# A change to a kernel

A Trainium2 kernel in Tile. Each change is traced through the code before it is run; then its result is given, and at the end why.

## The inputs

From the reference program:

~~~python
D_MODEL = 1024
BATCH = 1
SEQ = 512
DEPTH = 1
CHUNK = 64
Q_BLOCK = 128
N_META = 16
SB_HEADS = 8
SB_HEAD_DIM = 64
GLA_HEADS = 4
GLA_HEAD_DK = 128
GLA_HEAD_DV = 256
GATE_RANK = 16
GATE_TAU = 16.0
D_FF = 2816
CONV_W = 3
N_BRANCHES = 2
EPS = 1e-6
SB_WIDTH = SB_HEADS * SB_HEAD_DIM
GLA_K_WIDTH = GLA_HEADS * GLA_HEAD_DK
GLA_V_WIDTH = GLA_HEADS * GLA_HEAD_DV
IN_WIDTHS = (SB_WIDTH, SB_WIDTH, SB_WIDTH, GLA_K_WIDTH, GLA_K_WIDTH, GLA_V_WIDTH, GLA_V_WIDTH, GATE_RANK, N_BRANCHES * D_MODEL)
IN_TOTAL = 3 * SB_WIDTH + 2 * GLA_K_WIDTH + 2 * GLA_V_WIDTH + GATE_RANK + N_BRANCHES * D_MODEL
kernel_name = "hybrid_stickbreak_gla_convffn_block"
_drawn_inputs = setup_inputs
def setup_inputs(seed: int = 0) -> dict:
    key = jax.random.key(seed)
    ks = jax.random.split(key, 20)
    f32 = jnp.float32
    def nrm(k, shape, scale):
        return jax.random.normal(k, shape, f32) * scale
    def gain(k, n):
        return 1.0 + 0.02 * jax.random.normal(k, (DEPTH, n), f32)
    return {
        "x": nrm(ks[0], (BATCH, SEQ, D_MODEL), 1.0),
        "meta_tokens": nrm(ks[1], (N_META, D_MODEL), 1.0),
        "norm_mix_pre": gain(ks[2], D_MODEL),
        "w_in": nrm(ks[3], (DEPTH, D_MODEL, IN_TOTAL), D_MODEL ** -0.5),
        "w_gk_up": nrm(ks[4], (DEPTH, GATE_RANK, GLA_K_WIDTH), GATE_RANK ** -0.5),
        "b_gk": nrm(ks[5], (DEPTH, GLA_K_WIDTH), 0.1),
        "gla_head_norm": gain(ks[6], GLA_HEAD_DV),
        "w_sb_out": nrm(ks[7], (DEPTH, SB_WIDTH, D_MODEL), SB_WIDTH ** -0.5),
        "w_gla_out": nrm(ks[8], (DEPTH, GLA_V_WIDTH, D_MODEL), GLA_V_WIDTH ** -0.5),
        "w_o": nrm(ks[9], (DEPTH, D_MODEL, D_MODEL), D_MODEL ** -0.5),
        "norm_mix_post": gain(ks[10], D_MODEL),
        "norm_ffn_pre": gain(ks[11], D_MODEL),
        "w_ffn_up": nrm(ks[12], (DEPTH, D_MODEL, D_FF), D_MODEL ** -0.5),
        "w_ffn_gate": nrm(ks[13], (DEPTH, D_MODEL, D_FF), D_MODEL ** -0.5),
        "conv_w": nrm(ks[14], (DEPTH, CONV_W, D_FF), CONV_W ** -0.5),
        "conv_b": nrm(ks[15], (DEPTH, D_FF), 0.02),
        "w_ffn_down": nrm(ks[16], (DEPTH, D_FF, D_MODEL), D_FF ** -0.5),
        "norm_ffn_post": gain(ks[17], D_MODEL),
    }
def setup_inputs(seed=0):
    import zlib
    import numpy as np
    out = dict(_drawn_inputs(seed))
    spreads = {}
    factors = {'gla_head_norm': 4.892,
     'norm_mix_post': 3.547,
     'norm_ffn_pre': 3.407,
     'conv_b': 4.79,
     'norm_ffn_post': 4.973}
    for name, (base, spread) in spreads.items():
        noise = np.random.default_rng([zlib.crc32(name.encode()), seed]).standard_normal(out[name].shape)
        drawn = base * np.exp(spread * noise) if base else spread * noise
        out[name] = __import__('jax').numpy.asarray(drawn.astype(out[name].dtype))
    for name, factor in factors.items():
        out[name] = (out[name] * factor).astype(out[name].dtype)
    return out
~~~

## The kernel

This version passes the check below. Parts that the changes do not touch are left out, as marked.

~~~python
import math
from contextlib import ExitStack
import concourse.bass as bass
import concourse.tile as tile
from concourse import mybir
from concourse.masks import make_identity
from concourse._compat import with_exitstack
F32 = mybir.dt.float32
F32R = mybir.dt.float32r
I32 = mybir.dt.int32
AF = mybir.ActivationFunctionType
ALU = mybir.AluOpType
PSUM = bass.MemoryType.PSUM
P = 128
D = 1024
KT = D // P
NM = 16
SEQ = 512
T = NM + SEQ
SPLIT = 272
T0 = 14
TQ = T - T0
ALL = ((0, SPLIT), (SPLIT, T))
LATE = ((T0, SPLIT), (SPLIT, T))
OUTS = ((0, SPLIT - T0), (SPLIT - T0, TQ))
FFNS = ((0, 256), (256, TQ))
SBH, SBD = 8, 64
GH, GK, GV = 4, 128, 256
RANK = 16
FF = 2816
FT = FF // P
EPS = 1e-6
SET_LN_EXP = 6
C_SBQ, C_SBK, C_SBV = 0, 512, 1024
C_GQ, C_GK, C_GV, C_GR, C_LR = 1536, 2048, 2560, 3584, 4608
C_MSB, C_MGLA = 4624, 5648
CHUNKS = [(0, 128), (128, 128), (256, 128), (384, 128), (512, 16)]
WARM = 6
EASY = 4
EARLY = 3
WIDE, LEVELS = (64, 32), (16, 8, 4, 2, 1)
KB, QB = 32, 16
@with_exitstack
def block_kernel(ctx: ExitStack, tc: tile.TileContext, x, meta_tokens, norm_mix_pre, w_in, w_gk_up, b_gk,
# ... lines 45 to 53 left out
    psm = ctx.enter_context(tc.tile_pool(name="psm", bufs=2, space=PSUM))
    pss = ctx.enter_context(tc.tile_pool(name="pss", bufs=2, space=PSUM))
    cst = ctx.enter_context(tc.tile_pool(name="cst", bufs=1))
    wp = ctx.enter_context(tc.tile_pool(name="wp", bufs=3))
    def mmt(name):
        return psm.tile([P, 1024], F32, tag="mm", name=name)
    def pst(name, tag="s"):
        return pss.tile([P, 512], F32, tag=tag, name=name)
    def f32(ap):
        return ap.bitcast(F32)
    last_raw = [None]
    def load_w(src, nk, name, hi_out=None, lo_out=None, lo_eng=pool, into=None):
        ncol = src.shape[-1]
        raw = wp.tile([P, nk, ncol], F32, tag="raw", name=f"raw_{name}")
        sp.dma_start(raw, src)
        last_raw[0] = raw
        if hi_out is None:
            hi_out = (into or wp).tile([P, nk, ncol], F32R, tag="wh", name=f"wh_{name}", bufs=2)
            lo_out = (into or wp).tile([P, nk, ncol], F32R, tag="wl", name=f"wl_{name}", bufs=2)
        act.copy(hi_out, raw)
        if lo_eng is None:
            return raw, hi_out, lo_out
        lo_eng.tensor_tensor(out=lo_out, in0=raw, in1=f32(hi_out), op=ALU.subtract)
        return hi_out, lo_out
    def cols(w, c0, n=P):
        return w[:, c0 : c0 + n].rearrange("(k p) m -> p k m", p=P)
    def wrows(w, k0, nk, c0, c1):
        return w[k0 * P : (k0 + nk) * P, c0:c1].rearrange("(k p) m -> p k m", p=P)
    last_pr = [None]
    def proj(w, xh, xl, segs, name, apart=False, only=None, pt=None, by_part=False):
        wh, wl = w
        nk, m = wh.shape[1], wh.shape[2]
        (l0, l1), (_, l2) = segs
# ... lines 87 to 93 left out
        for grp in ([[s] for s in segs] if apart else [segs]):
            for n, (k, a, b) in enumerate(steps):
                for dst, lo, hi in grp:
                    last_pr[0] = pe.matmul(dst, a[:, k, :], b[:, k, lo:hi], start=n == 0, stop=n == len(steps) - 1)
        return pt if begins else pt[:m, 512 - l1 + l0 : 512 + l2 - l1]
    last_exp = [None]
    last_r = [None]
    def rstd_of(pl, ss, n, name, between=None, rest=None):
        shp = list(ss.shape)
        r0 = pl.tile(shp, F32, tag=f"rs_r{shp[1]}", name=f"r0_{name}")
        act.activation(r0, ss, AF.Ln, scale=1.0 / n, bias=rest[0] if rest else epst[: shp[0]])
        last_exp[0] = act.activation(r0, r0, AF.Exp, scale=-0.5)
        v = pl.tile(shp, F32, tag=f"rs_v{shp[1]}", name=f"v_{name}")
# ... lines 107 to 109 left out
        a = pl.tile(shp, F32, tag=f"rs_a{shp[1]}", name=f"a_{name}")
# ... lines 111 to 117 left out
    last_low = [None]
    def split(hi, lo, src):
        act.copy(hi, src)
        last_low[0] = dve.tensor_tensor(out=lo, in0=src, in1=f32(hi), op=ALU.subtract)
    def split_v(hi, lo, src):
        dve.tensor_copy(hi, src)
        return dve.tensor_tensor(out=lo, in0=src, in1=f32(hi), op=ALU.subtract)
    def tables(n):
        return act.add_instruction(mybir.InstLoadActFuncSet(
            act_func_set_id=n, name=nc.get_next_instruction_name(), engine=mybir.EngineType.Activation, ins=[], outs=[]))
    def sigmoid(pl, x, m, nm, bufs=1, tag="lse", out=None):
        e = pl.tile(list(x.shape), F32, tag=tag, name=f"lse{nm}", bufs=bufs)
# ... lines 130 to 134 left out
        if m is not None:
            dve.tensor_tensor(out=e, in0=m, in1=e, op=ALU.subtract)
        else:
            dve.scalar_tensor_tensor(out=e, in0=x, scalar=0.0, in1=e, op0=ALU.min, op1=ALU.subtract)
        out = e if out is None else out
        act.activation(out, e, AF.Exp)
        return out
    epst = cst.tile([P, 1], F32, name="epst")
    dve.memset(epst, EPS)
    tables(SET_LN_EXP)
    ident = cst.tile([P, P], F32, name="ident")
    make_identity(nc, ident)
    p00 = ExitStack()
    p0c = p00.enter_context(tc.tile_pool(name="p0c", bufs=1, side="right"))
    tri = cst.tile([P, P], F32R, name="tri")
    neg1 = cst.tile([P, P], F32R, name="neg1")
    ucum = cst.tile([P, P], F32, name="ucum")
    tmpc = p0c.tile([P, P], F32, name="tmpc")
    pool.memset(tmpc, -1.0)
    pool.tensor_copy(neg1, tmpc)
    pool.affine_select(out=tmpc, in_=tmpc, compare_op=ALU.is_ge, fill=0.0, base=0, pattern=[[-1, P]], channel_multiplier=1)
    pool.tensor_copy(tri, tmpc)
    pool.memset(ucum, 1.0 / 16.0)
    pool.affine_select(out=ucum, in_=ucum, compare_op=ALU.is_ge, fill=0.0, base=0, pattern=[[1, P]], channel_multiplier=-1)
    ghT = cst.tile([P, 2], F32, name="ghT")
    cw = cst.tile([P, 4, FT], F32, name="cw")
    p1 = ExitStack()
    ph = p1.enter_context(tc.tile_pool(name="ph", bufs=1))
    hnh = ph.tile([P, KT, T], F32R, name="hnh")
    hnl = ph.tile([P, KT, T], F32R, name="hnl")
    gT = cst.tile([P, KT], F32, name="gT")
    g1T = cst.tile([P, KT], F32, name="g1T")
    g2T = cst.tile([P, KT], F32, name="g2T")
    mT = cst.tile([P, NM - T0, KT], F32, name="mT")
    last_yg = [None]
    last_hi = [None]
    def split_g(pl, hi, lo, src, g, nm, lo_eng=dve):
        y = pl.tile([P, *src.shape[1:]], F32, tag="yg", name=f"yg{nm}", bufs=4)
        last_yg[0] = dve.tensor_tensor(out=y, in0=src, in1=g.unsqueeze(2).broadcast_to(list(src.shape)), op=ALU.mult)
        last_hi[0] = act.copy(hi, y)
        return lo_eng.tensor_tensor(out=lo, in0=y, in1=f32(hi), op=ALU.subtract)
    with tc.tile_pool(name="p0", bufs=2, side="right") as p0:
        xts = {i: p0.tile([P, D], F32, name=f"xt{i}", bufs=1) for i in range(1, 5)}
        xm = p0.tile([P, P], F32, name="xm", bufs=1)
        g8 = p0.tile([KT, P], F32, name="g8", bufs=1)
        for i in (1, 2):
            sp.dma_start(xts[i], x[(i - 1) * P : i * P, :])
        sp.dma_start(g8, norm_mix_pre[0].rearrange("(k p) -> k p", p=P))
        sp.dma_start(xm, meta_tokens.rearrange("t (k p) -> (t k) p", p=P))
        def warm(n, nm):
            tp = pst(f"warm{nm}", "z")
            for _ in range(n):
                pe.matmul(tp[:, :P], ident, ident, start=True, stop=True)
        warm(10, 0)
        tp = pst("g")
        pe.transpose(tp[:, :KT], g8, ident[:KT, :KT])
        act.copy(gT, tp[:, :KT])
        same = p0.tile([P, P], F32, name="same", bufs=1)
        pool.memset(same, 1.0)
        sv = same.rearrange("p (t k) -> p t k", k=KT)
        pool.affine_select(out=sv, in_=sv, compare_op=ALU.is_ge, fill=0.0, base=0, pattern=[[-KT, NM], [0, KT]], channel_multiplier=1)
        sel = pool.affine_select(out=sv, in_=sv, compare_op=ALU.is_ge, fill=0.0, base=KT - 1, pattern=[[KT, NM], [0, KT]], channel_multiplier=-1)
        def stats(i, after=None):
            xt = xts.get(i, xm)
            junk = p0.tile([P, D], F32, tag="junk", name=f"junk{i}", bufs=1)
            ss = p0.tile([P, 1], F32, tag="ss", name=f"ss{i}")
            with tc.issue_after(after.ins) if after else ExitStack():
                act.activation(junk[:, : xt.shape[1]], xt, AF.Square, accum_out=ss)
            if not i:
                tp = pst("ssm")
                pe.matmul(tp[:, :1], same, ss, start=True, stop=True)
                ss = tp[:, :1]
            return rstd_of(p0, ss, D, f"in{i}")
        def scaled(xt, r, eng):
            if eng is act:
                return act.mul(xt, xt, r)
            return eng.tensor_scalar(out=xt, in0=xt, scalar1=r, scalar2=None, op0=ALU.mult)
        def turned(i, r):
            for b in range(2):
                scaled(xts[i][:, 512 * b : 512 * b + 512], r, SC[i][b])
            tps = []
            for b in range(2):
                tps.append(pst(f"tp{i}_{b}", "sz"[i % 2]))
                for k in range(4):
                    c = (4 * b + k) * P
                    with tc.issue_after(last_pr[0].ins) if i > 2 else ExitStack():
                        last_tp[0] = pe.transpose(tps[b][:, k * P : (k + 1) * P], xts[i][:, c : c + P], ident)
            return tps
        def parted(i, b, tp):
            t, ks = slice(NM + (i - 1) * P, NM + i * P), slice(4 * b, 4 * b + 4)
            return split_g(p0, hnh[:, ks, t], hnl[:, ks, t], tp.rearrange("p (k t) -> p k t", k=4), gT[:, ks], f"{i}_{b}", LO[i][b])
        last_tp = [None]
        SC = {1: (dve, dve), 2: (act, dve), 3: (dve, dve), 4: (act, act)}
        LO = {1: (pool, pool), 2: (dve, pool), 3: (dve, pool), 4: (dve, pool)}
        first = {}
        d1 = stats(1)
        d2 = stats(2, last_exp[0])
        t1 = turned(1, d1)
        parted(1, 0, t1[0])
        d0 = stats(0, last_exp[0])
        r0 = last_r[0]
        t2 = turned(2, d2)
        with tc.issue_after(last_exp[0].ins):
            raw, *first["k"] = load_w(cols(w_in, C_GK), KT, "gk0", lo_eng=None)
        xs = scaled(xm, d0, act)
        tp = pst("tpm")
        last_tp[0] = pe.transpose(tp[:, :P], xm, ident)
        with tc.issue_after(xs.ins):
            parted(1, 1, t1[1])
        parted(2, 0, t2[0])
        with tc.issue_after(r0.ins):
            low2 = parted(2, 1, t2[1])
        split_g(p0, hnh[:, :, :NM], hnl[:, :, :NM], tp[:, :P].rearrange("p (t k) -> p k t", k=KT), gT, "m")
        hi2 = last_hi[0]
        with tc.issue_after(last_yg[0].ins):
            dve.tensor_tensor(out=first["k"][1], in0=raw, in1=f32(first["k"][0]), op=ALU.subtract)
        for i in (3, 4):
            sp.dma_start(xts[i], x[(i - 1) * P : i * P, :])
        rlr = cst.tile([P, KT, RANK], F32, name="rlr")
        sp.dma_start(rlr, cols(w_in, C_LR, RANK))
        with tc.issue_after(last_tp[0].ins):
            warm(WARM, 1)
        first["pt"] = proj(first["k"], hnh, hnl, ALL, "gk0", only=[0], by_part=True)
        d3 = stats(3, hi2)
        d4 = stats(4, last_exp[0])
        for i, d in ((3, d3), (4, d4)):
            for b, tp in enumerate(turned(i, d)):
                low4 = parted(i, b, tp)
        cr = p0.tile([FT, 4, P], F32, name="cr", bufs=1)
        sp.dma_start(cr[:, 0:3, :], conv_w.rearrange("r (m p) -> m r p", p=P))
        sp.dma_start(cr[:, 3, :], conv_b[0].rearrange("(m p) -> m p", p=P))
        small = []
        for t, src in ((ghT, gla_head_norm[0]), (g1T, norm_mix_post[0]), (g2T, norm_ffn_pre[0]), (mT, meta_tokens[T0:, :])):
            n = src.shape[0] // P if len(src.shape) == 1 else src.shape[0] * KT
            r = p0.tile([n, P], F32, name=f"small{len(small)}", bufs=1)
            sp.dma_start(r, src.rearrange("(k p) -> k p" if len(src.shape) == 1 else "t (k p) -> (t k) p", p=P))
            small.append((t, r, n))
        with tc.issue_after(last_tp[0].ins):
            tp = pst("cwt")
            for r in range(4):
# ... lines 275 to 285 left out
    p00.close()
    p2 = ExitStack()
    po_ = p2.enter_context(tc.tile_pool(name="po_", bufs=1, side="right"))
    oh = po_.tile([P, 8, TQ], F32R, name="oh")
    ol = po_.tile([P, 8, TQ], F32R, name="ol")
    pst_ = p2.enter_context(tc.tile_pool(name="stg", bufs=1, side="right"))
    def sb_proj(j):
        r = []
        for nm, c0 in (("k", C_SBK), ("q", C_SBQ), ("v", C_SBV)):
            t = pst_.tile([P, T], F32, tag=nm, name=f"raw_{nm}{j}")
            act.copy(t, proj(load_w(cols(w_in, c0 + j * P), KT, f"s{nm}{j}"), hnh, hnl, ALL, f"s{nm}{j}"))
            r.append(t)
        return r
    with ExitStack() as pgs:
        pgc = pgs.enter_context(tc.tile_pool(name="pgc", bufs=1))
        mk = {}
        for h in LEVELS:
            with tc.issue_after(low4.ins) if h < EASY else ExitStack():
                w = pgc.tile([P, 64], F32, tag="mw", name=f"mw{h}", bufs=2)
# ... lines 305 to 310 left out
                m = pgc.tile([P, QB], F32, name=f"mk{h}")
                with tc.issue_after(last_yg[0].ins):
                    dve.tensor_reduce(out=m, in_=w.rearrange("p (r i) -> p i r", i=QB), op=ALU.add, axis=mybir.AxisListType.X)
                mk[h] = m
        mkd = pgc.tile([P, KB], F32, name="mkd")
        with tc.issue_after(last_yg[0].ins):
            dve.tensor_reduce(out=mkd, in_=ident.rearrange("p (r i) -> p i r", i=KB), op=ALU.add, axis=mybir.AxisListType.X)
        G = pgc.tile([P, 5, 512], F32, name="G")
        with tc.tile_pool(name="plr", bufs=2) as plr:
            wst = plr.tile([P, KT, 48], F32R, name="wst", bufs=1)
            pool.memset(f32(wst), 0.0)
            with tc.issue_after(last_exp[0].ins):
                act.copy(wst[:, :, 0:RANK], rlr)
            wst_lo = pool.tensor_tensor(out=wst[:, :, 32 : 32 + RANK], in0=rlr, in1=f32(wst[:, :, 0:RANK]), op=ALU.subtract)
            with tc.issue_after(last_exp[0].ins), tc.issue_after(wst_lo.ins):
                first["q"] = load_w(cols(w_in, C_GQ), KT, "gq0")
            wg = plr.tile([P, 512], F32R, name="wg", bufs=1)
            pool.memset(f32(wg), 0.0)
            rwg = plr.tile([RANK, 512], F32, name="rwg", bufs=1)
            sp.dma_start(rwg, w_gk_up)
            with tc.issue_after(last_yg[0].ins):
                for q in (0, 32, 96):
                    dve.tensor_copy(wg[q : q + RANK, :], rwg)
                dve.tensor_tensor(out=wg[64 : 64 + RANK, :], in0=rwg, in1=f32(wg[0:RANK, :]), op=ALU.subtract)
            bbc = plr.tile([P, 512], F32, name="bbc", bufs=1)
            sp.dma_start(bbc, b_gk[0].partition_broadcast(P))
            gst = plr.tile([P, T], F32R, name="gst", bufs=1)
            pool.memset(f32(gst), 0.0)
            for lo, hi in ALL:
                lr = pst(f"lr{lo}", "z")[:, : hi - lo]
                for k in range(KT):
                    for b, xx in enumerate((hnh, hnl)):
                        last_lr = pe.matmul(lr[:48], wst[:, k, :], xx[:, k, lo:hi], start=k == 0 and b == 0, stop=k == KT - 1 and b == 1)
                if not lo:
                    first["lr"] = last_lr
                act.copy(gst[0:RANK, lo:hi], lr[0:RANK])
                act.copy(gst[64 : 64 + RANK, lo:hi], lr[0:RANK])
                act.copy(gst[96 : 96 + RANK, lo:hi], lr[32 : 32 + RANK])
                dve.tensor_tensor(out=gst[32 : 32 + RANK, lo:hi], in0=lr[0:RANK], in1=f32(gst[0:RANK, lo:hi]), op=ALU.subtract)
            for c, (t, n) in enumerate(CHUNKS):
                pc = pst(f"pg{c}", "sz"[c % 2])
                pe.matmul(pc[:n], gst[:, t : t + n], wg, start=True, stop=True)
                X = plr.tile([P, 512], F32, tag="X", name=f"X{c}", bufs=5)
                dve.tensor_tensor(out=X[:n], in0=pc[:n], in1=bbc[:n], op=ALU.add)
                e = plr.tile([P, 512], F32, tag="e", name=f"e{c}", bufs=5)
                act.activation(e[:n], X[:n], AF.Abs)
                act.activation(e[:n], e[:n], AF.Exp, scale=-1.0)
                act.activation(e[:n], e[:n], AF.Ln, bias=1.0)
                dve.scalar_tensor_tensor(out=G[:n, c, :], in0=X[:n], scalar=0.0, in1=e[:n], op0=ALU.min, op1=ALU.subtract)
        def gla_proj(h):
            r = []
            for nm, c0, sc in (("k", C_GK + h * P, 1.0), ("q", C_GQ + h * P, GK ** -0.5)):
                w = first[nm] if h == 0 else load_w(cols(w_in, c0), KT, f"g{nm}{h}")
                if h == 0 and nm == "k":
                    pt = first["pt"]
                    proj(w, hnh, hnl, ALL, f"g{nm}{h}", only=[1], pt=pt)
                    pt = pt[:, 512 - 272 : 768]
                else:
                    with tc.issue_after(first["lr"].ins) if h == 0 else ExitStack():
                        pt = proj(w, hnh, hnl, ALL, f"g{nm}{h}", apart=h == 0)
                t = pgc.tile([P, T], F32, tag=f"g{nm}", name=f"g{nm}{h}", bufs=2)
                act.mul(t, pt, sc)
                r.append(t)
            vT = pgc.tile([P, 2, T], F32, tag="gv", name=f"gv{h}", bufs=2)
            for u in range(2):
                pt = proj(load_w(cols(w_in, C_GV + (2 * h + u) * P), KT, f"gv{h}_{u}", lo_eng=pool if h or u else dve), hnh, hnl, ALL, f"gv{h}_{u}")
                act.copy(vT[:, u, :], pt)
            return (*r, vT)
        pg = pgs.enter_context(tc.tile_pool(name="pg", bufs=1))
        kts = [pg.tile([P, T], F32, name=f"kt{i}") for i in range(2)]
        for kt in kts:
            pool.memset(kt, 0.0)
        def gla(h, k, q, vT):
# ... lines 384 to 386 left out
            cum = pg.tile([P, T], F32, tag="cum", name=f"cum{h}", bufs=1)
            act.copy(cum, pt[:, :T])
            attT = pg.tile([P, T], F32, tag="attT", name=f"attT{h}", bufs=1)
            pool.memset(attT, 0.0)
            near = pg.tile([P, 5, KB], F32, tag="near", name=f"near{h}", bufs=1)
# ... lines 392 to 400 left out
            def factors(lv, n, kt):
                nb = n // (2 * lv)
                cv = cum[:, :n].rearrange("p (b l) -> p b l", l=2 * lv)
                Dt = pg.tile([P, T], F32, tag="D", name=f"D{h}_{lv}", bufs=2)
                dv = Dt[:, :n].rearrange("p (b l) -> p b l", l=2 * lv)
                dve.tensor_tensor(out=dv, in0=cv, in1=cv[:, :, lv - 1 : lv].broadcast_to([P, nb, 2 * lv]), op=ALU.subtract)
                act.activation(dv[:, :, lv:], dv[:, :, lv:], AF.Exp)
                act.activation(dv[:, :, :lv], dv[:, :, :lv], AF.Exp, scale=-1.0)
                qt = pg.tile([P, 264], F32, tag="qt", name=f"qt{h}_{lv}", bufs=2)
# ... lines 410 to 417 left out
            for lv in WIDE:
                kt = kts[lv == 32]
                qt = factors(lv, 512, kt)
                pl = pst(f"pl{h}_{lv}", "z")
                for b in range(4 * 64 // lv):
                    c, r = divmod(b * lv, 64)
                    pe.matmul(pl[2 * r : 2 * r + lv, c * lv : c * lv + lv], kt[:, 2 * lv * b : 2 * lv * b + lv],
                              qt[:, b * lv : b * lv + lv], start=True, stop=True, skip_group_check=True)
                for r in range(0, 128, 2 * lv):
                    act.copy(av[r : r + lv, :, r + lv : r + 2 * lv], pl[r : r + lv, : 4 * lv].rearrange("p (c t) -> p c t", c=4))
            for i, lv in enumerate(LEVELS):
                n = 512 if lv >= 16 else T
                kt = kts[i % 2]
                qt = factors(lv, n, kt)
                pl = pst(f"pl{h}_{lv}", "z")
                some = blocks if n == T else blocks[:16]
                for c, r, t, kn in some:
                    pe.matmul(pl[r : r + kn, c * QB : c * QB + kn // 2], kt[:, t : t + kn], qt[:, t // 2 : (t + kn) // 2],
                              start=True, stop=True, skip_group_check=True)
                for rows, c, kn in ((P, slice(0, 4), KB), (16, slice(4, 5), 16)):
# ... lines 438 to 441 left out
                    dve.copy_predicated(near[:rows, c, :kn].rearrange("p c (b l) -> p c b l", l=2 * lv)[:, :, :, lv:],
                                        m.unsqueeze(1).broadcast_to([rows, nc_, nb, lv]),
                                        pl[:rows, c.start * QB : c.stop * QB].rearrange("p (c t) -> p c t", t=QB)[:, :, : kn // 2]
                                        .rearrange("p c (b l) -> p c b l", l=lv))
            for r in range(0, P, KB):
                act.copy(av[r : r + KB, :, r : r + KB], near[r : r + KB, 0:4, :])
            act.copy(attT[:16, 512:T], near[:16, 4, :16])
            ah = pg.tile([P, T], F32R, tag="ah", name=f"ah{h}", bufs=1)
            al = pg.tile([P, T], F32R, tag="al", name=f"al{h}", bufs=1)
            split(ah, al, attT)
            vh = pg.tile([P, 5, GV], F32R, tag="vh", name=f"vh{h}", bufs=1)
            vl = pg.tile([P, 5, GV], F32R, tag="vl", name=f"vl{h}", bufs=1)
# ... lines 454 to 462 left out
            eq = pg.tile([P, T], F32, tag="D", name=f"eq{h}", bufs=2)
            act.activation(eq[:, P:], cum[:, P:], AF.Exp)
            dve.tensor_tensor(out=eq[:, P:], in0=eq[:, P:], in1=q[:, P:], op=ALU.mult)
            qh = pg.tile([P, T - P], F32R, tag="qh", name=f"qh{h}", bufs=1)
            ql = pg.tile([P, T - P], F32R, tag="ql", name=f"ql{h}", bufs=1)
            split(qh, ql, eq[:, P:])
            el = pg.tile([P, 4], F32, tag="el", name=f"el{h}", bufs=2)
            cc = cum[:, :512].rearrange("p (c t) -> p c t", c=4)
            act.activation(el.unsqueeze(2), cc[:, :, P - 1 : P], AF.Exp)
            kd = pg.tile([P, T], F32, tag="D", name=f"kd{h}", bufs=2)
            kdv = kd[:, :512].rearrange("p (c t) -> p c t", c=4)
            dve.tensor_tensor(out=kdv, in0=cc, in1=cc[:, :, P - 1 : P].broadcast_to([P, 4, P]), op=ALU.subtract)
            act.activation(kd[:, :512], kd[:, :512], AF.Exp, scale=-1.0)
            dve.tensor_tensor(out=kd[:, :512], in0=kd[:, :512], in1=k[:, :512], op=ALU.mult)
# ... lines 477 to 479 left out
            kh = pg.tile([P, 512], F32R, tag="kh", name=f"kh{h}", bufs=1)
            kl = pg.tile([P, 512], F32R, tag="kl", name=f"kl{h}", bufs=1)
            split(kh, kl, tp)
            ob = pg.tile([P, 5, GV], F32, tag="ob", name=f"ob{h}", bufs=1)
            ss = pg.tile([P, 5], F32, tag="ss", name=f"gss{h}", bufs=2)
            dve.memset(ss, 1.0)
            junk = pg.tile([P, GV], F32, tag="gj", name=f"gj{h}", bufs=1)
            S = None
            for c, (t, n) in enumerate(CHUNKS):
# ... lines 489 to 497 left out
                if c < 4:
# ... lines 499 to 502 left out
                    Sn = pg.tile([P, GV], F32, tag="S", name=f"S{h}_{c}", bufs=2)
# ... lines 504 to 507 left out
                    S = Sn
                    Sh = pg.tile([P, GV], F32R, tag="Sh", name=f"Sh{h}_{c}", bufs=2)
                    Sl = pg.tile([P, GV], F32R, tag="Sl", name=f"Sl{h}_{c}", bufs=2)
# ... lines 511 to 514 left out
            sr = pg.tile([P, 2, TQ], F32, tag="sr", name=f"sr{h}", bufs=2)
            for u in (2 * h, 2 * h + 1):
                pt = proj(load_w(cols(w_in, C_GR + u * P), KT, f"gr{u}"), hnh, hnl, LATE, f"gr{u}")
                v = sr[:, u - 2 * h, :]
                act.copy(v, pt)
                e = sigmoid(pg, v, None, f"r{u}")
                dve.scalar_tensor_tensor(out=v, in0=v, scalar=ghT[:, u - 2 * h : u - 2 * h + 1], in1=e, op0=ALU.mult, op1=ALU.mult)
            for c0, ncs in ((0, 2), (2, 2), (4, 1)):
# ... lines 523 to 527 left out
                t, e = CHUNKS[c0][0], CHUNKS[c0 + ncs - 1][0] + CHUNKS[c0 + ncs - 1][1]
                lo = max(t, T0)
                d = (slice(None), slice(2 * h, 2 * h + 2), slice(lo - T0, e - T0))
                g = pg.tile([P, 2, 256], F32, tag="gated", name=f"gated{h}_{c0}", bufs=1)[:, :, : e - lo]
                dve.tensor_tensor(out=g, in0=tp.rearrange("p (u t) -> p u t", u=2)[:, :, lo - t : e - t], in1=sr[:, :, lo - T0 : e - T0], op=ALU.mult)
                split(oh[d], ol[d], g)
        kqv = gla_proj(0)
# ... lines 535 to 537 left out
    pm = p1.enter_context(tc.tile_pool(name="pm", bufs=1))
    sbh = pm.tile([P, 4, T], F32R, name="sbh")
    sbl = pm.tile([P, 4, T], F32R, name="sbl")
    tg = pm.tile([P, 8, TQ], F32, name="tg")
    with tc.tile_pool(name="pa", bufs=1) as pa:
        last_v = [None]
        def sb_parts(j, k, q, v):
            ks = pa.tile([P, 2, T], F32R, tag="ks", name=f"ks{j}")
            qh = pa.tile([P, 2, T], F32R, tag="qh", name=f"qh{j}")
            ql = pa.tile([P, 2, T], F32R, tag="ql", name=f"ql{j}")
            sc = SBD ** -0.5
            for hd in range(2):
                o, n = slice(64 * hd, 64 * hd + 64), slice(64 - 64 * hd, 128 - 64 * hd)
                act.copy(ks[o, hd, :], k[o])
                with tc.issue_after(last_v[0].ins) if j == 2 else ExitStack():
                    dve.tensor_tensor(out=ks[n, hd, :], in0=k[o], in1=f32(ks[o, hd, :]), op=ALU.subtract)
                act.mul(qh[o, hd, :], q[o], sc)
                dve.scalar_tensor_tensor(out=ql[o, hd, :], in0=q[o], scalar=sc, in1=f32(qh[o, hd, :]), op0=ALU.mult, op1=ALU.subtract)
                act.copy(qh[n, hd, :], f32(qh[o, hd, :]))
                dve.tensor_copy(ql[n, hd, :], f32(ql[o, hd, :]))
            vs = pa.tile([P, 5, 2, P], F32R, tag="vs", name=f"vs{j}")
            for c0, ncs, rows in ((0, 4, P), (4, 1, 16)):
# ... lines 560 to 563 left out
                split(vs[:rows, c0 : c0 + ncs, :, 0:64], vs[:rows, c0 : c0 + ncs, :, 64:128], tv)
            return ks, qh, ql, vs
        def logits(dst, w, hd, ks, qs, st):
            for i in range(2):
                pe.matmul(dst, w[0][:, hd, ks], w[1 + i][:, hd, qs], start=st and i == 0, stop=False, skip_group_check=True)
        def softplus(z, n, rows, nm, i):
            e = pa.tile([P, 512], F32, tag="e", name=f"e{nm}", bufs=2)
            act.activation(e[:rows, :n], z, AF.Abs)
            act.activation(e[:rows, :n], e[:rows, :n], AF.Exp, scale=-1.0)
            act.activation(e[:rows, :n], e[:rows, :n], AF.Ln, bias=1.0)
            v = pa.tile([P, 512], F32, tag="v", name=f"v{nm}", bufs=2)
            dve.scalar_tensor_tensor(out=v[:rows, :n], in0=z, scalar=0.0, in1=e[:rows, :n], op0=ALU.max, op1=ALU.add)
            return v
        def strict(ap, base, pattern):
            pool.affine_select(out=ap, in_=ap, compare_op=ALU.is_ge, fill=0.0, base=base, pattern=pattern, channel_multiplier=-1)
        def parts(src, tag, nm, rows, n, shape, bufs=1):
            hi = pa.tile(shape, F32R, tag=tag + "h", name=f"{tag}h{nm}", bufs=bufs)
            lo = pa.tile(shape, F32R, tag=tag + "l", name=f"{tag}l{nm}", bufs=bufs)
            last_v[0] = split_v(hi[:rows, :n], lo[:rows, :n], src)
            return hi, lo
        def two(dst, lhs, hl, c1):
            for i in range(2):
                pe.matmul(dst, lhs, hl[i][c1], start=False, stop=False, skip_group_check=True)
        def weights(z, rows, n, nm, masks, tag, bufs, later=()):
            w = pa.tile([P, 512], F32, tag="w", name=f"w{nm}", bufs=2)
            act.activation(w[:rows, :n], z, AF.Exp)
            masks(w)
            for c, f in later:
                dve.tensor_tensor(out=w[:rows, c], in0=w[:rows, c], in1=f, op=ALU.mult)
            return parts(w[:rows, :n], tag, nm, rows, n, [P, n], bufs)
        def passed(nm, vp, rows, n, cs, tag):
            s = pst(f"s{nm}")[:, :n]
            for i in range(2):
                pe.matmul(s, neg1[:rows, :], vp[i][:rows, cs], start=i == 0, stop=i == 1)
            e = pa.tile([P, n], F32, tag=f"E{tag}", name=f"E{nm}")
            act.activation(e, s, AF.Exp)
            return e
        def sb(j, ks, qh, ql, vs):
            qk = (ks, qh, ql)
            S = slice
            o32 = pa.tile([P, T], F32, tag="o32", name=f"o32_{j}")
# ... lines 605 to 623 left out
            def mask3(w):
                w = w[:, :288].rearrange("p (h t) -> p h t", h=2)
                strict(w[:, :, :P], -1, [[0, 2], [1, P]])
                dve.tensor_tensor(out=w[:, :, P:], in0=w[:, :, P:], in1=e4, op=ALU.mult)
# ... lines 628 to 634 left out
            def add_halves(hd, src, t0, n):
                lo = pa.tile([64, 512], F32, tag="lo", name=f"lo{j}_{hd}_{t0}")
                act.copy(lo[:, :n], src[64:128])
                dve.tensor_tensor(out=o32[64 * hd : 64 * hd + 64, t0 : t0 + n], in0=src[0:64], in1=lo[:, :n], op=ALU.add)
            for hd in range(2):
                add_halves(hd, pm16[:, 16 * hd : 16 * hd + 16], 0, 16)
            for hd in range(2):
                wts = []
                e = e3[:, hd, :]
                for i in (2, 1, 0):
                    t = max(i * P, NM)
                    n = T - t
                    nm = f"{i}{j}_{hd}"
# ... lines 648 to 661 left out
                po = pst(f"po{j}_{hd}")
                ops = [(t - NM, vs[:, i, hd, :], b) for i, t, wt in reversed(wts) for b in wt]
                ops += [(384 - NM, vs[:, 3, hd, :], b[:, 144 * hd : 144 * hd + 144]) for b in w3]
                ops += [(512 - NM, vs[:16, 4, hd, :], b[:16, 32 * hd + 16 : 32 * hd + 32]) for b in ws]
                ops.append(ops.pop(1))
                for q, (c, a, b) in enumerate(ops):
                    pe.matmul(po[:, c:], a, b, start=q == 0, stop=q == len(ops) - 1, skip_group_check=True)
                add_halves(hd, po, NM, 512)
            split_v(sbh[:, j, :], sbl[:, j, :], o32)
            last_v[0] = low
        def gated_gla(j):
            pt = proj(load_w(cols(w_in, C_MGLA + j * P), KT, f"mg{j}"), hnh, hnl, LATE, f"mg{j}")
            e = sigmoid(pa, pt, tg[:, j, :], f"g{j}")
            pt = proj(load_w(cols(w_gla_out, j * P), 8, f"go{j}"), oh, ol, OUTS, f"go{j}")
            dve.tensor_tensor(out=tg[:, j, :], in0=pt, in1=e, op=ALU.mult)
# ... lines 677 to 683 left out
        p2.close()
        p2 = ExitStack()
        pe_ = p2.enter_context(tc.tile_pool(name="pe_", bufs=1, side="right"))
        gates, mh, ml = {}, {}, {}
        def gate_sb(j):
            gates[j] = pe_.tile([P, TQ], F32, tag=f"mh{j}", name=f"gate{j}")
            m = pe_.tile([P, TQ], F32, tag=f"ml{j}", name=f"min{j}")
            pt = proj(load_w(cols(w_in, C_MSB + j * P), KT, f"ms{j}"), hnh, hnl, LATE, f"ms{j}")
            sigmoid(pe_, pt, m, f"s{j}", 2, out=gates[j])
        for j in range(8):
            gate_sb(j)
    pr = p2.enter_context(tc.tile_pool(name="pr", bufs=1, side="right"))
    woh = pr.tile([P, 8, 512], F32R, name="woh")
    wol = pr.tile([P, 8, 512], F32R, name="wol")
    NT = NM - T0
    m2 = pr.tile([P, 8, NT], F32, name="m2")
    zero = pr.tile([1, P + 512], F32R, name="zero")
    pool.memset(f32(zero), 0.0)
    sel = pr.tile([P, 2, NT], F32, name="sel")
# ... lines 703 to 706 left out
    def meta_products(k0, half, raw):
        for kk in range(2):
            for c in range(2):
                g = 64 * kk + 32 * c
                pe.matmul(meta[g : g + NT, half * 256 : half * 256 + 256], m2[:, k0 + kk, :], raw[:, kk, c * 256 : c * 256 + 256],
                          start=False, stop=False, skip_group_check=True)
    late = None
    for j in range(8):
        e = pr.tile([P, TQ], F32, tag="e", name=f"mix{j}", bufs=2)
# ... lines 716 to 721 left out
        mh[j] = pe_.tile([P, TQ], F32R, tag=f"mh{j}", name=f"mh{j}")
        ml[j] = pe_.tile([P, TQ], F32R, tag=f"ml{j}", name=f"ml{j}")
        split(mh[j], ml[j], e)
        dve.tensor_copy(m2[:, j, :], e[:, : NM - T0])
        if j % 2:
            load_w(wrows(w_o, j - 1, 2, 512, D), 2, f"o{j}", hi_out=woh[:, j - 1 : j + 1, :], lo_out=wol[:, j - 1 : j + 1, :])
            late = j - 1, 1, last_raw[0]
    meta_products(*late)
    p1.close()
    p3 = ExitStack()
    pf = p3.enter_context(tc.tile_pool(name="pf", bufs=1))
    hb = pf.tile([P, 4, D], F32, name="hb")
    dr = ctx.enter_context(tc.tile_pool(name="dr", bufs=1, space=bass.MemoryType.DRAM))
    hbd = dr.tile([4, P, D], F32, name="hbd")
    pn = p3.enter_context(tc.tile_pool(name="pn", bufs=1))
    h2h = pn.tile([P, KT, TQ], F32R, name="h2h")
    h2l = pn.tile([P, KT, TQ], F32R, name="h2l")
    wx = p3.enter_context(tc.tile_pool(name="wx", bufs=1))
    with tc.tile_pool(name="pw", bufs=1) as pw:
        g1bc = pw.tile([P, D], F32, name="g1bc")
        act.dma_start(g1bc, norm_mix_post[0].partition_broadcast(P))
        xr = pw.tile([P, 4, D], F32, name="xr")
        act.dma_start(xr, x.rearrange("(i p) d -> p i d", p=P))
        g2bc = pw.tile([P, D], F32, name="g2bc")
        act.dma_start(g2bc, norm_ffn_pre[0].partition_broadcast(P))
        sq = pw.tile([P, 5, 2], F32, name="sq")
        sq2 = pw.tile([P, 5, 2], F32, name="sq2")
        def gained(i, pt, hf):
            c = slice(hf * 512, hf * 512 + 512)
            pt = pos[(i - 1) // 2][:, (i - 1) % 2 * 512 : (i - 1) % 2 * 512 + 512] if pt is None else pt
            junk = pw.tile([P, 512], F32, tag="junk", name=f"wj{i}_{hf}")
            act.activation(junk, pt, AF.Square, accum_out=sq[:, i, hf : hf + 1])
            dve.tensor_tensor(out=hb[:, i - 1, c], in0=pt, in1=g1bc[:, c], op=ALU.mult)
        def whole(i, sq, nm):
            ss = pw.tile([P, 1], F32, tag="ss", name=f"{nm}{i}", bufs=2)
            dve.tensor_tensor(out=ss, in0=sq[:, i, 0:1], in1=sq[:, i, 1:2], op=ALU.add)
            return rstd_of(pw, ss, D, f"{nm}{i}")
# ... lines 759 to 761 left out
        def normed(i):
            h, xi = hb[:, i - 1, :], xr[:, i - 1, :]
            r = whole(i, sq, "mix")
            for hf in range(2):
                c = slice(hf * 512, hf * 512 + 512)
                dve.scalar_tensor_tensor(out=h[:, c], in0=h[:, c], scalar=r, in1=xi[:, c], op0=ALU.mult, op1=ALU.add)
                junk = pw.tile([P, 512], F32, tag="junk", name=f"wk{i}_{hf}")
                last_wk[0] = act.activation(junk, h[:, c], AF.Square, accum_out=sq2[:, i, hf : hf + 1])
            r = whole(i, sq2, "ffn")
            y = ys[i] = pw.tile([P, D], F32, tag="y", name=f"y{i}", bufs=2)
# ... lines 772 to 774 left out
        def turned(i, b):
            t, y = slice((i - 1) * P, i * P), ys[i]
            tp = pst(f"ht{i}_{b}")
            with tc.issue_after(last_mm[0].ins):
                for k in range(4):
                    c = (4 * b + k) * P
                    last_ht = pe.transpose(tp[:, k * P : (k + 1) * P], y[:, c : c + P], ident)
            ks = slice(4 * b, 4 * b + 4)
            with tc.issue_after(last_wk[0].ins) if i == 3 else ExitStack():
                split(h2h[:, ks, t], h2l[:, ks, t], tp.rearrange("p (k t) -> p k t", k=4))
            last_tr[0] = last_ht
        def mini():
# ... lines 787 to 793 left out
            def rstd(src, nm):
                s = pw.tile([P, KT, nt], F32, tag="msq", name=f"msq{nm}")
                act.activation(s, src, AF.Square)
                tp = pst(f"ms{nm}")
                yield
                pe.matmul(tp[:, : nt * KT], ones, s.rearrange("p k t -> p (k t)"), start=True, stop=True)
                ss = pw.tile([P, nt], F32, tag="mss", name=f"mss{nm}")
                dve.tensor_reduce(out=ss, in_=tp[:, : nt * KT].rearrange("p (k t) -> p t k", t=nt), op=ALU.add, axis=mybir.AxisListType.X)
                return rstd_of(pw, ss, D, nm).unsqueeze(1).broadcast_to([P, KT, nt])
            h = pw.tile([P, KT, nt], F32, name="hm")
# ... lines 804 to 806 left out
            g = pw.tile([P, KT, nt], F32, name="hmg")
# ... lines 808 to 810 left out
            yield
        def gate_half(pt, w, lo, hi, between={}):
            wh, wl = w
            for k in range(KT):
                for q, (a, b) in enumerate(((wh, h2h), (wh, h2l), (wl, h2h))):
                    last_mm[0] = pe.matmul(pt[:, lo:hi], a[:, k, :], b[:, k, lo:hi], start=lo == 0 and k == 0 and q == 0,
                                           stop=k == KT - 1 and q == 2, skip_group_check=True)
                    if 3 * k + q in between:
                        between[3 * k + q]()
        ones = pw.tile([P, P], F32, name="ones")
        pool.memset(ones, 1.0)
        last_mm = [None]
        def second(i, between={}):
            t = (i - 1) * P + NM - T0
            ops = [(m[k][:, t : t + P], w[:, k, :]) for k in range(8) for m, w in ((mh, woh), (mh, wol), (ml, woh))]
            pt = pst(f"wob{i}", "z")
            for q, (a, b) in enumerate(ops):
                last_mm[0] = pe.matmul(pt, a, b, start=q == 0, stop=q == len(ops) - 1)
                if q in between:
                    between[q]()
            return pt
# ... lines 832 to 838 left out
        pos = [mmt("wo12"), mmt("wo34")]
        def first_half(i, ks):
            t = slice(i * P + NM - T0, i * P + P + NM - T0)
            for k in ks:
                a, b = (w[:, k % 2, :] for w in pairs[k // 2])
                for q, (m, w) in enumerate(((mh, a), (mh, b), (ml, a))):
                    last_mm[0] = pe.matmul(pos[i // 2][:, (i % 2) * 512 : (i % 2) * 512 + 512], m[k][:, t], w, start=k == 0 and q == 0, stop=k == 7 and q == 2)
# ... lines 846 to 851 left out
        for i in range(4):
            with tc.issue_after(last_mm[0].ins):
                first_half(i, range(4, 8))
            if i == 0:
# ... lines 856 to 860 left out
        mc = pw.tile([P, 512], F32, name="mc")
# ... lines 862 to 881 left out
    NP, HT = FT // 2, SEQ // 2
    pq = ctx.enter_context(tc.tile_pool(name="pq", bufs=1, side="right"))
    S2, A12, A22, S4, S3 = range(5)
    As = pq.tile([P, 5, NP, HT], F32, name="As")
    A11 = pq.tile([P, 2, NP, HT], F32R, tag="first", name="A11")
    S1 = pq.tile([P, 2, NP, HT], F32R, tag="second", name="S1")
    with tc.tile_pool(name="pu", bufs=2) as pu:
        for m in range(FT):
# ... lines 890 to 893 left out
            if m % 2 == 0:
                yp = pu.tile([P, 3, HT], F32, tag="yp", name=f"yp{m}", bufs=1)
                y = yp[:, 0:2, :].rearrange("p s t -> p (s t)")
                dst = y
            else:
                y = pu.tile([P, SEQ], F32, tag="y", name=f"cy{m}", bufs=1)
# ... lines 900 to 916 left out
            p = m // 2
            dve.tensor_tensor(out=yp[:, 2, :], in0=yp[:, 1, :], in1=As[:, A22, p, :], op=ALU.subtract)
            for o, i in ((A11, 0), (S1, 2)):
                split(o[:, 0, p, :], o[:, 1, p, :], yp[:, i, :])
            dve.tensor_tensor(out=As[:, S3, p, :], in0=yp[:, 0, :], in1=yp[:, 1, :], op=ALU.subtract)
            dve.tensor_tensor(out=As[:, S2, p, :], in0=yp[:, 2, :], in1=yp[:, 0, :], op=ALU.subtract)
            dve.tensor_tensor(out=As[:, S4, p, :], in0=As[:, S2, p, :], in1=As[:, A12, p, :], op=ALU.add)
    with tc.issue_after(last_gelu.ins):
        tables(SET_LN_EXP)
    p3.close()
    with tc.tile_pool(name="pd", bufs=1, reuse_waits="tile") as pd:
        wd = w_down.rearrange("(q s p) m -> s p q m", s=2, p=P)
        HC = D // 2
        CH = [(q, min(2, NP - q)) for q in range(0, NP, 2)]
        p1 = pd.tile([P, 2, HC], F32, name="p1")
        yb = pd.tile([P, 4, D], F32, name="yb")
        g3bc = pd.tile([P, D], F32, name="g3bc")
        junk = pd.tile([P, HC], F32, name="dj")
        ssq = pd.tile([P, 4, 2], F32, name="ssq")
        tw = pd.tile([P, NP, HC], F32, name="tw")
        L, R = slice(0, HC), slice(HC, D)
        def block(s, c, q, nk):
            return wd[s][:, q : q + nk, c]
        def raw_of(s, c, q, nk, nm):
            r = wp.tile([P, nk, HC], F32, tag="raw", name=f"raw_{nm}{q}")
            last_raw[0] = sp.dma_start(r, block(s, c, q, nk))
            return r
        turn = [0]
        def product(nm, operand, source, dsts, first, last, beside=None, apart=False):
            ops, mm = [], [None, None]
            for n, (q, nk) in enumerate(CH):
# ... lines 948 to 950 left out
                wh = pl_.tile([P, nk, HC], F32R, tag="wh", name=f"wh_{nm}{q}", bufs=2)
                wl = pl_.tile([P, nk, HC], F32R, tag="wl", name=f"wl_{nm}{q}", bufs=2)
# ... lines 953 to 962 left out
                for i, k, j, a, b in ops:
                    with tc.issue_after(mm[0].ins) if apart and i and n == len(CH) - 1 else ExitStack():
                        mm[i] = pe.matmul(dsts[i], a, b, start=first and k == 0 and j == 0, stop=last and k == NP - 1 and j == 2, skip_group_check=True)
                ops = []
        def whole(o):
            return lambda q, nk, nm: (o[:, 0, q : q + nk, :], o[:, 1, q : q + nk, :])
        def late_split(o):
            def of(q, nk, nm):
                sh = pd.tile([P, nk, HT], F32R, tag="sh", name=f"sh_{nm}{q}", bufs=3)
                sl = pd.tile([P, nk, HT], F32R, tag="sl", name=f"sl_{nm}{q}", bufs=3)
                split(sh, sl, As[:, o, q : q + nk, :])
                return sh, sl
            return of
        def plain(s, c, nm):
            return lambda q, nk: raw_of(s, c, q, nk, nm)
        def add(c, nm, q, nk):
            r = c(q, nk)
            t = tw[:, q : q + nk, :]
            dve.tensor_tensor(out=t, in0=t, in1=r, op=ALU.add)
            return t
        def kept(t):
            return lambda q, nk: t[:, q : q + nk, :]
        def by_transfer(t, s, c):
            return lambda n, q, nk: pool.dma_start(out=t[:, q : q + nk, :], in_=block(s, c, q, nk), accum_op=ALU.add)
        def halves(t):
            return [t[:, i * HC : i * HC + HC] for i in range(2)]
        def square(i, src, h):
            act.activation(junk, src, AF.Square, accum_out=ssq[:, i, h : h + 1])
        def gain(i, src, c):
            dve.tensor_tensor(out=yb[:, i, c], in0=src, in1=g3bc[:, c], op=ALU.mult)
        def finish(i, c, src):
            rest = []
            for f in (1.0, -0.5):
                rest.append(pd.tile([P, 1], F32, tag=f"s{f}", name=f"s{f}_{i}", bufs=2))
                dve.tensor_scalar(out=rest[-1], in0=ssq[:, i, 1:2], scalar1=f / D, scalar2=f * EPS, op0=ALU.mult, op1=ALU.add)
            r = rstd_of(pd, ssq[:, i, 0:1], D, f"out{i}", lambda: gain(i, src, c), rest)
            for hf in range(2):
                c = slice(hf * HC, hf * HC + HC)
                dve.scalar_tensor_tensor(out=yb[:, i, c], in0=yb[:, i, c], scalar=r, in1=hbr[:, i, c], op0=ALU.mult, op1=ALU.add)
                (sp if hf else act).dma_start(out[i * P : (i + 1) * P, c], yb[:, i, c])
# ... lines 1003 to 1006 left out
        def later(*jobs):
            def of(n, q, nk):
                for job in jobs:
                    job(n, q, nk)
            return of
        def t1(n, q, nk):
            add(plain(0, R, "t1"), "t1", q, nk)
        def t2(shift):
            def of(n, q, nk):
                if 0 <= n + shift < len(CH):
                    add(kept(tv), "t2", *CH[n + shift])
            return of
        def t4(odd):
            def of(n, q, nk):
                if n % 2 == odd:
                    r = raw_of(1, L, q, nk, "t4")
                    with tc.issue_after(last_low[0].ins):
                        add(lambda q, nk: r, "t4", q, nk)
            return of
        qa = [pst("dA0"), pst("dA1", "z")]
        product("p1", whole(A11), lambda q, nk: first.get(q, tw[:, q : q + nk, :]), qa, True, True, t1)
        tv = pq.tile([P, NP, HC], F32, tag="first", name="tv")
# ... lines 1029 to 1032 left out
        qd = halves(mmt("dD"))
        product("p5", whole(S1), kept(tw), qd, True, True, t2(-3))
        for i in range(2):
            act.copy(yb[:, 2 + i, R], qd[i])
        qb = halves(mmt("dB"))
        product("p6", late_split(S2), kept(tw), qb, True, True, t2(3))
        for i in range(2):
            dve.tensor_tensor(out=yb[:, i, R], in0=qb[i], in1=p1[:, i, :], op=ALU.add)
        product("p3", late_split(S4), kept(tv), qd, False, True, later(by_transfer(tv, 0, R), t4(0)))
        hbr = pq.tile([P, 2 * NP * HT], F32, tag="second", name="hbr")[:, : 4 * D].rearrange("p (i d) -> p i d", d=D)
# ... lines 1043 to 1067 left out
_INS = ["x", "meta_tokens", "norm_mix_pre", "w_in", "w_gk_up", "b_gk", "gla_head_norm", "w_sb_out", "w_gla_out", "w_o",
        "norm_mix_post", "norm_ffn_pre", "w_ffn_up", "w_ffn_gate", "conv_w", "conv_b", "w_ffn_down", "norm_ffn_post"]
_OUTS = [((1, SEQ, D), "float32")]
def kernel(**inputs):
# ... lines 1072 to 1077 left out
    for name in _INS:
        a = _np.ascontiguousarray(inputs[name])
        arrays[f"in_{name}_dram"] = a
        args.append(nc.dram_tensor(f"in_{name}_dram", a.shape, mybir.dt.from_np(a.dtype), kind="ExternalInput").ap())
    for i, (shape, dtype) in enumerate(_OUTS):
        args.append(nc.dram_tensor(f"out_{i}_dram", shape, mybir.dt.from_np(_np.dtype(dtype)), kind="ExternalOutput").ap())
# ... lines 1084 to 1088 left out
~~~

## The check

Each version is built for the chip and then run in the instruction-level simulator with its race detector on. The run must end, and the outputs must be finite and agree with the reference within bounds. A version can fail by a data race, a semaphore race, a deadlock, NaN or inf, wrong values, a read of memory that it has not written, or a refusal by the build. The simulator fills memory that was never written with NaN and refuses most reads of bytes that still belong to an earlier tile. Tile gives a tile its slot at its first write; tiles of one tag take their slots in the order in which the code first writes them, while other ready work may be reordered; a deadlock over slots is found when the kernel is built. The race detector takes semaphore waits and drains, with what follows from them, as order. Queue order serves between TensorE's matmuls and transposes, except in the row-tile case below; on another engine it does not order a compute instruction's write after an earlier compute instruction's read, whatever the distance. It also counts as data races, when nothing orders them, two engines on one PSUM bank and 32-partition quadrant, reads included; two matmuls from different row tiles of one tiling mode into one bank and quadrant; and two Pool instructions in which different Q7 cores both read or both write the same 16 partitions, the cores being counted from each operand's start partition. A wait on an engine's compute instruction covers its earlier compute instructions. Most reads of SBUF or PSUM bytes last written under another tensor's name are refused, padding included.

## Change 1, to the kernel above

~~~diff
--- before.py
+++ after.py
@@ -168,11 +168,12 @@
     mT = cst.tile([P, NM - T0, KT], F32, name="mT")
     last_yg = [None]
     last_hi = [None]
-    def split_g(pl, hi, lo, src, g, nm, lo_eng=dve):
+    def split_g(pl, hi, lo, src, g, nm, lo_eng=dve, behind=None):
         y = pl.tile([P, *src.shape[1:]], F32, tag="yg", name=f"yg{nm}", bufs=4)
         last_yg[0] = dve.tensor_tensor(out=y, in0=src, in1=g.unsqueeze(2).broadcast_to(list(src.shape)), op=ALU.mult)
         last_hi[0] = act.copy(hi, y)
-        return lo_eng.tensor_tensor(out=lo, in0=y, in1=f32(hi), op=ALU.subtract)
+        with tc.issue_after(behind.ins) if behind else ExitStack():
+            return lo_eng.tensor_tensor(out=lo, in0=y, in1=f32(hi), op=ALU.subtract)
     with tc.tile_pool(name="p0", bufs=2, side="right") as p0:
         xts = {i: p0.tile([P, D], F32, name=f"xt{i}", bufs=1) for i in range(1, 5)}
         xm = p0.tile([P, P], F32, name="xm", bufs=1)
@@ -220,9 +221,9 @@
                     with tc.issue_after(last_pr[0].ins) if i > 2 else ExitStack():
                         last_tp[0] = pe.transpose(tps[b][:, k * P : (k + 1) * P], xts[i][:, c : c + P], ident)
             return tps
-        def parted(i, b, tp):
+        def parted(i, b, tp, behind=None):
             t, ks = slice(NM + (i - 1) * P, NM + i * P), slice(4 * b, 4 * b + 4)
-            return split_g(p0, hnh[:, ks, t], hnl[:, ks, t], tp.rearrange("p (k t) -> p k t", k=4), gT[:, ks], f"{i}_{b}", LO[i][b])
+            return split_g(p0, hnh[:, ks, t], hnl[:, ks, t], tp.rearrange("p (k t) -> p k t", k=4), gT[:, ks], f"{i}_{b}", LO[i][b], behind)
         last_tp = [None]
         SC = {1: (dve, dve), 2: (act, dve), 3: (dve, dve), 4: (act, act)}
         LO = {1: (pool, pool), 2: (dve, pool), 3: (dve, pool), 4: (dve, pool)}
@@ -241,12 +242,13 @@
         last_tp[0] = pe.transpose(tp[:, :P], xm, ident)
         with tc.issue_after(xs.ins):
             parted(1, 1, t1[1])
-        parted(2, 0, t2[0])
+        split_g(p0, hnh[:, :, :NM], hnl[:, :, :NM], tp[:, :P].rearrange("p (t k) -> p k t", k=KT), gT, "m")
+        ygm = last_yg[0]
+        parted(2, 0, t2[0], ygm)
         with tc.issue_after(r0.ins):
-            low2 = parted(2, 1, t2[1])
-        split_g(p0, hnh[:, :, :NM], hnl[:, :, :NM], tp[:, :P].rearrange("p (t k) -> p k t", k=KT), gT, "m")
+            parted(2, 1, t2[1])
         hi2 = last_hi[0]
-        with tc.issue_after(last_yg[0].ins):
+        with tc.issue_after(ygm.ins):
             dve.tensor_tensor(out=first["k"][1], in0=raw, in1=f32(first["k"][0]), op=ALU.subtract)
         for i in (3, 4):
             sp.dma_start(xts[i], x[(i - 1) * P : i * P, :])
~~~

### Trace

1. The diff, hunk by hunk.
- Hunk 1: `split_g` gains `behind`; only its last instruction, the `lo_eng.tensor_tensor` subtract into `lo`, goes under `tc.issue_after(behind.ins)`. No tile, tag or shape changes.
- Hunk 2: `parted` gains `behind` and hands it on.
- Hunk 3: the meta `split_g` ("m") moves ahead of `parted(2, 0, ...)`; `ygm` keeps its multiply; `parted(2, 0)` gets `behind=ygm`; the name `low2` is dropped; `hi2` now names another ScalarE copy; the subtract into `first["k"][1]` is queued after `ygm`. Touched: SBUF tag "yg" (4 slots), PSUM tags "s" and "z" of `pss` (2 slots each), `hnh`, `hnl`, the VectorE and ScalarE queue edges.

2. Arguments and names. Does `behind` land in the right parameter? The call passes `p0, hi, lo, src, g, nm, LO[i][b], behind`, eight positionals against `pl, hi, lo, src, g, nm, lo_eng, behind`. Calls without it take `ExitStack()`. `if behind` tests an instruction handle, the same kind of object as `last_exp[0]`, which `stats` tests with `if after`; `ygm` is the return of `dve.tensor_tensor`, and `.ins` was already taken from `last_yg[0]`. Is `low2` read later? No printed line reads it; the mask loop uses `low4`. Some later lines are left out and are not guessed at.

3. The moved read. `tp` at the new position is `tp = pst("tpm")`, written by `pe.transpose(tp[:, :P], xm, ident)`. Between that line and the moved call stands only `parted(1, 1, t1[1])`, whose `tp` is a parameter. The view `tp[:, :P]` as p k t with k=8 is [128, 8, 16], columns 0..127, all written by that transpose. `gT` was written by `act.copy(gT, tp[:, :KT])` earlier. Outputs: meta writes tokens 0..15 of `hnh`/`hnl`, `parted(1, ·)` tokens 16..143, `parted(2, ·)` tokens 144..271. The ranges are disjoint, so the order among them changes no value.

4. PSUM tag "s", 2 slots, in order of first write: g, tp2_0, tp2_1 or ssm, tpm. Taken from the code: `"sz"[1 % 2]` is "z", so t1 sits on "z"; `stats(0)` writes ssm before `turned(2)`, and `"sz"[0]` is "s". The order is therefore g, ssm, tp2_0, tp2_1, tpm.
- ssm: second slot, free.
- tp2_0: needs a release of g or ssm; that of g is given by `act.copy(gT, ...)`.
- tp2_1: needs ssm released, by the readers in `rstd_of` (partly left out).
- tpm: both slots hold tp2_0 and tp2_1. One must be released, and the only reader of each is the multiply `dve.tensor_tensor(out=y, in0=src, ...)` in `parted(2, 0)` or `parted(2, 1)`.
So the tpm transpose depends on a multiply that the code now writes after the meta multiply. The edge of hunk 1 spares that multiply: `behind` covers only the subtract. Taken alone, this chain has no cycle.

5. SBUF tag "yg", `bufs=4`. Tiles of one tag are first written in code order, and the first write of each `y` is exactly that multiply. Before the change the order was yg1_0, yg1_1, yg2_0, yg2_1, ygm, then yg3_0 to yg4_1. There yg2_0 was written third, released tp2_0, and tpm followed; ygm, fifth, took a slot that an earlier "yg" tile had released. After the change the order is yg1_0, yg1_1, ygm, yg2_0, yg2_1. Slot count is no obstacle: ygm is third, yg2_0 fourth, yg2_1 reuses a released slot, such as yg1_0's. The order is the obstacle:
- the multiply into ygm reads tpm, so it follows the transpose into tpm;
- that transpose needs an "s" slot, so it follows the multiply into yg2_0 or yg2_1;
- those multiplies are first writes of "yg" tiles written after ygm in the code, so they follow the multiply into ygm.
Can tpm take a slot ahead of tp2_1? No: `turned(2, d2)` writes tp2_0 and tp2_1 before `pst("tpm")` is written, on the same tag. Does another reader free tp2_0 or tp2_1? `t2[0]` and `t2[1]` go only to `parted`, and a release follows all accessors. The three instructions wait on each other on every schedule. This is a deadlock over slots, which the build finds.

6. The new edge on the subtract. `LO[2][0]` is `dve` and `ygm` is a VectorE instruction, so the edge is drawn: subtract 2_0 follows multiply m. Subtract 2_0 feeds `hnl` and the release of yg2_0, neither of which multiply m needs. The edge adds no second cycle. It suggests that multiply 2_0 was meant to run ahead of multiply m, which the tag order of step 5 forbids.

7. `tc.issue_after(r0.ins)` around `parted(2, 1)`. `last_r[0]` is set in lines of `rstd_of` that are left out; the block is unchanged and `r0` precedes all of "yg" 2_x in the code.

8. `hi2` is now `act.copy(hi, y)` of `parted(2, 1)` rather than of meta. It serves as `after` in `stats(3, hi2)`, so the Square of `xts[3]` queues behind it. That Square needs only the DMA of `xts[3]` and the `junk` and `ss` slots, released by earlier `stats` calls; copy 2_1 does not depend on it. Ordering only, no data.

9. The subtract into `first["k"][1]` reads `raw` and `first["k"][0]`, written by `sp.dma_start(raw, src)` and `act.copy(hi_out, raw)` in `load_w`. `ygm` is the same instruction that `last_yg[0]` named before, the meta multiply. The data dependences are Tile's; the queue edge is as it was.

10. Tag "z": warm0, tp1_0, tp1_1, then warm1 under `issue_after(last_tp[0].ins)`, behind the tpm transpose. tp1_0 and tp1_1 are read by multiplies 1_0 and 1_1, first and second on "yg", and release normally. These banks cannot help tpm, since `pst("tpm")` takes the default tag "s". warm1 and the later `proj` merely stall behind the cycle.

11. Engines and banks. No operand changes engine or memory: each multiply has one PSUM input on VectorE, and the Pool subtracts read SBUF `y` and `hi` only. Each PSUM tile here has one non-TensorE reader, so no bank pairing is added. Space is unchanged.

12. Weighing. Values, operands and queue edges hold (steps 2, 3, 6 to 11). One fault stands, certain on every schedule given the first-write order of a tag: tpm needs an "s" slot that only the yg2_0 or yg2_1 multiply frees, and both now come after ygm, which reads tpm. The forecast is a deadlock, found at build before any simulation.

Verdict before the run: it deadlocks (chance of passing: 14 in 100).

### Result

The version deadlocked.

~~~text
DeadlockException: Deadlock detected!
Tile mw4_366 (needed by I-367, InstMemset from kernel.py::307) is waiting for a slot of tag 'mw' of pool 'pgc' (bufs=2); all of that tag's slots are held by mw16_354, mw8_360.
Tile raw_gv0_1_641 (needed by I-642, InstDMACopy from kernel.py::68) is waiting for a slot of tag 'raw' of pool 'wp' (bufs=3); all of that tag's slots are held by raw_gk0_193, raw_gq0_394, raw_gv0_0_585.
Tile tpm_199 (needed by I-200, InstMatmult from kernel.py::242) is waiting for a slot of tag 's' of pool 'pss' (bufs=2); all of that tag's slots are held by tp2_0_183, tp2_1_188.
If the tiles on a line above must be live at the same time, raise bufs= for their tag or give some of them another tag.
  line 1086, in kernel: with _tile.TileContext(nc, schedule_with_timeline_sim=True) as tc:
~~~

## Trying a fix

Step 5 found this fault: tpm_199, needed by I-200, waits on tag 's', held by tp2_0_183 and tp2_1_188; 'mw' and 'raw' stall behind. The repair must free tpm from the 2_x multiplies; tag 'z' needs only multiply 1_0, and keeps meta first.

~~~diff
--- before.py
+++ after.py
@@ -239,5 +239,5 @@
             raw, *first["k"] = load_w(cols(w_in, C_GK), KT, "gk0", lo_eng=None)
         xs = scaled(xm, d0, act)
-        tp = pst("tpm")
+        tp = pst("tpm", "z")
         last_tp[0] = pe.transpose(tp[:, :P], xm, ident)
         with tc.issue_after(xs.ins):
~~~

On "z" the order becomes warm0, tp1_0, tp1_1, tpm, warm1, so tpm waits for a slot that the multiply into yg1_0 can free, and that multiply precedes ygm. The "yg" order then closes no cycle, and no bank is added. The risk is a second cycle through left-out lines of `rstd_of`, or through warm1 and tp3_0, which follow on "z"; both look free, since tpm is released by multiply m alone. Chance of passing: 88 in 100.

The patched version passed the check.

The run confirms that moving tpm to tag "z" cures the fault; the patched version was not run on a chip. Step 5's claim that the three instructions wait on each other is borne out. "must free tpm from the 2_x multiplies" is too strong: with `parted(2, 0)` written first, the starting kernel passed. Given up: tp3_0 now waits for the slot of tpm or warm1. No run tested any hunk alone.

## Why change 1 failed

The case turns on the check's rule that tiles of one tag are first written in code order. The message shows the 's' side; the "yg" side follows from the code. Before the change the multiply into a "yg" tile written ahead of the meta one freed an 's' slot, so the same `pst("tpm")` was safe.

On a chip. The build stops while the instructions are being ordered, so no program exists and nothing reaches a chip.

The trace in hindsight. Step 5 decided it, on the slot order of step 4, which the message confirms. Step 11 is false in "Each PSUM tile here has one non-TensorE reader": warm0 and warm1 have none, and further readers of ssm may lie in left-out lines of `rstd_of`. Steps 2 (`low2`), 4 (release of ssm) and 7 (`last_r[0]`) rested on left-out lines. The message shows ssm released. The patched version passes without the name `low2`, with the `behind` edge, with the block under `r0` and with the new `hi2`, which settles steps 2, 6, 7 and 8 for the check. The edge of step 6 adds no order: the subtract follows its own multiply, which the "yg" order already puts behind the meta multiply.

To carry over. When a call is moved earlier in a Tile kernel, redo the first-write order of each tag it writes, and check that the slot for its input tile is not freed only by a call that now comes later on that same tag.
